# A change to a kernel

A Trainium2 kernel in raw Bass. Each change is traced through the code before it is run; then its result is given, and at the end why.

## The inputs

From the reference program:

~~~python
D_MODEL = 2048
BATCH = 1
SEQ = 256
DEPTH = 1
HEAD_DIM = 128
D_MIX = D_MODEL
GLA_HEADS = D_MIX // 2 // HEAD_DIM
GLA_DK = HEAD_DIM // 2
GLA_DV = HEAD_DIM
GLA_RANK = 16
GLA_TAU = 16.0
GLA_CHUNK = 64
FOX_HEADS = D_MIX // 4 // HEAD_DIM
FOX_BLOCK = 128
MEM_HEADS = 4
MEM_TOKENS = 256
N_OUT_HEADS = GLA_HEADS + FOX_HEADS + MEM_HEADS
D_FF = 4 * D_MODEL
EPS = 1e-6
N_MEM = 256
NSA_HEADS = 16
NSA_GROUPS = 4
NSA_HPG = NSA_HEADS // NSA_GROUPS
HEAD_DIM_2 = 64
NSA_WIDTH = NSA_HEADS * HEAD_DIM_2
KV_WIDTH = NSA_GROUPS * HEAD_DIM_2
CMP_LEN = 32
CMP_STRIDE = 16
CMP_HID = 2 * HEAD_DIM_2
SEL_BLK = 64
SEL_TOPN = 16
WIN = 512
Q_BLK = 128
FORCE_SCORE = 1e4
POOL_WINDOWS = (2, 4, 8, 16)
POOL_GROUPS = 4
POOL_WIDTH = D_MODEL // 2
POOL_GW = POOL_WIDTH // POOL_GROUPS
REL_BUCKETS = 32
REL_MAX_DIST = 2048
X_HEADS = 4
X_HEAD_DIM = 128
X_WIDTH = X_HEADS * X_HEAD_DIM
D_FF_2 = -(-8 * D_MODEL // (3 * 256)) * 256
_drawn_inputs = setup_inputs
def setup_inputs(seed=0):
    out = dict(first_inputs(seed))
    for name, value in second_inputs(seed + 1).items():
        if name != "x":
            out[name + "_2"] = value
    return out
def setup_inputs(seed=0):
    import zlib
    import numpy as np
    out = dict(_drawn_inputs(seed))
    spreads = {}
    factors = {'fox_q_norm_g': 8.0,
     'fox_k_norm_g': 8.0,
     'mem_norm_g': 6.809,
     'mem_q_norm_g': 8.0,
     'mem_k_norm_g': 8.0,
     'out_norm_g': 4.692,
     'mlp_norm_g': 2.924,
     'ln_ffn_post_2': 12.813,
     'cmp_pe_2': 16.68,
     'rel_bias_2': 7.553,
     'ln_mix_pre_2': 8.0,
     'ln_mix_post_2': 8.0,
     'ln_x_pre_2': 8.0,
     'ln_x_post_2': 8.0,
     'ln_mem_2': 8.0,
     'ln_ffn_pre_2': 3.119,
     'pool_scale_2': 8.0}
    for name, (base, spread) in spreads.items():
        noise = np.random.default_rng([zlib.crc32(name.encode()), seed]).standard_normal(out[name].shape)
        drawn = base * np.exp(spread * noise) if base else spread * noise
        out[name] = __import__('jax').numpy.asarray(drawn.astype(out[name].dtype))
    for name, factor in factors.items():
        out[name] = (out[name] * factor).astype(out[name].dtype)
    return out
~~~

## The kernel

This version passes the check below. Parts that the changes do not touch are left out, as marked.

~~~python
from contextlib import ExitStack
import numpy as np
import concourse.bass as bass
from concourse import mybir
F32 = mybir.dt.float32
F32R = mybir.dt.float32r
U32 = mybir.dt.uint32
BF16 = mybir.dt.bfloat16
ACT = mybir.ActivationFunctionType
ALU = mybir.AluOpType
AX = mybir.AxisListType.X
P = 128
S = 256
SB = S // P
D = 2048
KB = D // P
NT = 512
# ... lines 18 to 79 left out
C_MASK = C_PART + 8
# ... lines 81 to 83 left out
def hybrid_blocks_kernel(nc, a, c_base, c_bands, out):
    es = ExitStack()
    with es:
# ... lines 87 to 96 left out
        def sem(name):
            return es.enter_context(nc.semaphore(name))
        raw = sb("raw", [P, SLOTS, CK, NT])
        whi = sb("whi", [P, 4, 2, NT], F32R)
        wlo = sb("wlo", [P, 4, 2, NT], F32R)
# ... lines 102 to 117 left out
        ybuf = sb("ybuf", [P, SB, D], at=proj_at)
# ... lines 119 to 123 left out
        post_gain = sb("post_gain", [P, D], at=proj_at + 16384)
        gained = sb("gained", [P, SB, D], at=spots["mix"])
        whi_last = sb("whi_last", [P, 4, 2, NT], F32R, at=spots["xhi"])
        wlo_last = sb("wlo_last", [P, 4, 2, NT], F32R, at=spots["xlo"])
# ... lines 128 to 131 left out
        uhi2 = sb("uhi2", [P, 4, S], F32R, at=proj_at + 32768)
        ulo2 = sb("ulo2", [P, 4, S], F32R, at=proj_at + 36864)
# ... lines 134 to 154 left out
        pt = sb("pt", [P, 8, 2, P], at=wa + 16384)
# ... lines 156 to 205 left out
        junk2 = sb("junk2", [P, SB * NT], at=base_at + 4 * C_MASK)
# ... lines 207 to 209 left out
        ident = base[:, C_ID:C_ID + P]
        blkmask = base[:, C_BLK:C_BLK + 8]
        ps_a = es.enter_context(nc.psum_tensor("ps_a", [P, 4 * NT], F32))
        ps_b = es.enter_context(nc.psum_tensor("ps_b", [P, 4 * NT], F32))
# ... lines 214 to 219 stand in the diff
            return bank(n)[:, 0:cols].rearrange("p (n s) -> p s n", s=2)
        def streams(v):
            return v.rearrange("p (s n) -> p s n", s=2)
        gates = proj2[:, :, NGL:NU]
        w_loaded = [sem(f"w_loaded{i}") for i in range(SLOTS)]
        cw1_loaded = [sem(f"cw1_loaded{i}") for i in range(2)]
        band_loaded, wpool_loaded = sem("band_loaded"), sem("wpool_loaded")
        hi_done, lo_done, pe_half, evicted = sem("hi_done"), sem("lo_done"), sem("pe_half"), sem("evicted")
        ld = {n: sem(f"ld_{n}") for n in ("ident", "gains", "base", "gw2", "bias", "cmp", "gain", "first", "second")}
        gain_sb, table_in = sem("gain_sb"), sem("table_in")
        feature_squared, feature_summed = sem("feature_squared"), sem("feature_summed")
        first_flat = sem("first_flat")
        flat_hi, flat_lo = sem("flat_hi"), sem("flat_lo")
        flat_loaded = [[sem(f"{n}_flat{j}") for j in range(4)] for n in ("mem", "x")] + [[sem("mem2_flat")] * 4]
        tail_sb, tail_ps = sem("tail_turning"), sem("tail_turned")
        n_sq, n_var, n_std, n_rstd = sem("norm_sq"), sem("norm_var"), sem("norm_std"), sem("norm_rstd")
        t_ps, t_y, t_hi, t_lo = sem("t_ps"), sem("t_y"), sem("t_hi"), sem("t_lo")
        dve_order, act_order = sem("dve_order"), sem("act_order")
        post_sq, post_var, post_std, post_done = sem("post_sq"), sem("post_var"), sem("post_std"), sem("post_done")
        a_tps, a_tsb = sem("att_tps"), sem("att_tsb")
        a_log, a_max, a_exp, a_pps, a_psb, a_o = (
            sem(n) for n in ("att_logits", "att_max", "att_exp", "att_pps", "att_psb", "att_o"))
        gla = {n: sem("gla_" + n) for n in ("turned", "gates", "logs", "d", "e", "q", "k", "zero",
# ... lines 243 to 245 left out
        hn = {n: sem("headnorm_" + n) for n in ("sq", "var", "std", "rstd", "rows")}
        hd = {n: sem("heads_" + n) for n in ("rows", "rowed", "logits", "max", "exp", "turned", "pt", "out", "copied", "sq", "rstd",
                                             "over", "mixed")}
        o_ps, o_hi, o_lo = sem("o_turned"), sem("o_hi"), sem("o_lo")
        u_row_done, u_tps, u_hi, u_lo, d_add = sem("u_row"), sem("u_tps"), sem("u_hi"), sem("u_lo"), sem("down_added")
        row_tile, row_taken = sem("row_tile"), sem("row_taken")
        ns = {n: sem("nsa_" + n) for n in ("dup", "tk", "xpe", "zero", "t2", "t2s", "hid", "gelu", "hidt", "hidr", "kv", "kvs", "t1", "t1s",
                                           "log", "sub", "exp", "gate", "p", "pps", "psb", "oc", "cmp", "yps", "ysb", "pool",
# ... lines 254 to 260 stand in the diff
        at_c, at_q, at_t = 0, 0, 0
        q_after = []
        for name, tiles, chunks in (("memkv", 2, 4), ("in1", 2, 4), ("in1b", T1 - 1, 4), ("wout", 4, 4),
                                    ("mlp", 16, 8), ("in2", T2 - 1, 4), ("tail2", 1, 1), ("in2b", 1, 4), ("br", 8, 2),
                                    ("mixo", 4, 4), ("xk", 1, 4), ("xq", 1, 4), ("xv", 1, 4), ("xo", 4, 1), ("ffn", 11, 12)):
# ... lines 266 to 287 left out
        def _(sp):
            def load(c, src, dst=None, i=None, chunks=0):
                more = 0 if i is None else i
                if c >= SLOTS:
                    sp.wait_ge(lo_done, q_after[c - SLOTS] + more * (2 * chunks))
                d = raw[:, c % SLOTS] if dst is None else dst
                sp.dma_start(d, src).then_inc(w_loaded[c % SLOTS], 16)
# ... lines 295 to 313 left out
            def turned_memory(j):
                sp.dma_start(mem_t[:, 4 * j:4 * j + 4], a["mem_t"][:, 4 * j:4 * j + 4]).then_inc(flat_loaded[0][j], 16)
            sp.dma_start(mem_t[:, 0:2], a["mem_t"][:, 0:2]).then_inc(first_flat, 16)
            sp.dma_start(raw[:, 0, 0:2], rows(w1["memkv"], 0, 2 * P, 0)).then_inc(ld["first"], 16)
            sp.dma_start(mem_t[:, 2:4], a["mem_t"][:, 2:4]).then_inc(flat_loaded[0][0], 16)
            load(0, rows(w1["memkv"], 2 * P, 2 * P, 0), raw[:, 0, 2:4])
            turned_memory(1)
            sp.dma_start(raw[:, 1, 0:2], rows(w1["memkv"], 4 * P, 2 * P, 0)).then_inc(ld["second"], 16)
# ... lines 322 to 353 left out
            sp.wait_ge(pe_half, seg["in2"][1] + 4)
            for kv in range(2):
                sp.dma_start(cw1[kv][:], a["cmp_w1_2"][0, kv].rearrange("(l p) n -> p l n", p=P)).then_inc(cw1_loaded[kv], 16)
            linear("in2", 2, 6)
            sp.wait_ge(ns["hid"], 1)
            sp.dma_start(band[:].rearrange("p b w s -> p (b w s)"), c_bands).then_inc(band_loaded, 16)
# ... lines 360 to 378 left out
            def ffn_in(c, g, i=None):
                for n, w in enumerate((a["w_gate_2"][0], a["w_up_2"][0])):
                    for k in range(4):
                        cols = slice(g * NT, (g + 1) * NT) if i is None else bass.ds(i * NT + g * NT, NT)
# ... lines 383 to 387 left out
            ffn_in(c0 + 8, 1)
            with sp.Fori(0, ng - 2) as i:
                mlp_down(c0 + 16, 0, wd, i, 12)
                ffn_in(c0 + 20, 2, i)
# ... lines 392 to 401 stand in the diff
        s_psq, s_pvar, s_pstd, s_prstd = (small[:, 88 + 2 * n:90 + 2 * n] for n in range(4))
        s_diag = small[:, 16:32]
        s_max, s_sum, s_co, s_neg = small[:, 64:72], small[:, 72:80], small[:, 80:88], small[:, 240:248]
        s_hss, s_hstd, s_hrstd = small[:, 96:128], small[:, 128:160], small[:, 160:192]
# ... lines 406 to 409 left out
        O_PARTS = (slice(8, 12), slice(0, 8), slice(12, 16))
# ... lines 411 to 415 left out
        def branch_part(t, r, b):
            c = r * S if b else 2 * S + r * P
            return slice(c, c + (S if b else P))
# ... lines 419 to 432 left out
        norm_loaded = [None] + [sem(f"{n}_loaded") for n in ("x", "mem2")]
        QUADS = {}
        at = 0
        for name, kb in (("n3", 16), ("n4", 16), ("y1", 16), ("n5", 16), ("n6", 16)):
# ... lines 437 to 459 left out
        def _(act):
            order = [0]
            def link(ins):
                order[0] += 1
                ins.then_inc(act_order, 1)
                act.wait_ge(act_order, order[0])
# ... lines 466 to 471 left out
            def hi(q, i=None, halves=0, chunk=None, kn_=None, cols=NT):
# ... lines 473 to 483 left out
                if kn_ is None:
                    return copy(whi[:, q % 4, :, 0:cols], raw[:, c % SLOTS, 2 * j:2 * j + 2, 0:cols]).then_inc(hi_done, 1)
# ... lines 486 to 495 left out
            def post_squares(t, q_end):
                act.wait_ge(pe_half, q_end)
                if post_tile[0]:
                    act.wait_ge(post_sq, SB * post_tile[0])
                for b in range(SB):
                    nc.scalar.activation(junk2[:, b * NT:(b + 1) * NT], bank(2 * (t % 2) + b), ACT.Square,
                                               accum_out=s_pp[:, 4 * b + post_tile[0] % 4:4 * b + post_tile[0] % 4 + 1]
                                               ).then_inc(post_sq, 1)
# ... lines 504 to 539 left out
            def square_sums(n):
# ... lines 541 to 548 left out
                to = junk_mix if n < 4 else junk3
# ... lines 550 to 597 left out
            def load_post_gain(name):
                act.dma_start(post_gain[:], a[name][0:1, :].to_broadcast([P, D])).then_inc(ld["gain"], 16)
# ... lines 600 to 640 left out
            def exps(ps, half_):
                act.wait_ge(a_max, half_ + 1)
                for y in range(4 * half_, 4 * half_ + 4):
                    ins = nc.scalar.activation(pr[:, y], ps[:, y * S:(y + 1) * S], ACT.Exp, bias=s_neg[:, y:y + 1],
                                               accum_out=s_sum[:, y:y + 1])
                ins.then_inc(a_exp, 1)
            def probs(ps):
# ... lines 648 to 681 left out
            def head_squares(j, b):
# ... lines 683 to 685 left out
                for hh in range(4):
                    y = HEADS[j] + 4 * b + hh
                    ins = nc.scalar.activation(junk_q[:, 4 * b + hh], head_columns(j, b, hh), ACT.Square, scale=s_rstd[:, b:b + 1],
                                               accum_out=s_hss[:, y:y + 1])
# ... lines 690 to 849 left out
            def up_hi(g, i=None, base_=0, to=None, ps=None):
                more = 0 if i is None else i
                act.wait_ge(u_tps, base_ + g + 1 + more)
                to = (uhi if base_ else muhi) if to is None else to
                ps = ps_b[:, 1024:2048] if ps is None else ps
# ... lines 855 to 870 left out
            k0 = 16 + 16 * (ng - 2)
# ... lines 872 to 894 left out
            def sparse(n):
# ... lines 896 to 904 left out
                if n == 32:
                    act.wait_ge(ns["zero"], 1)
                    act.wait_ge(ns["hid"], 1)
                    for kv in range(2):
                        r = slice(kv * HD2, kv * HD2 + NSA_G * N_CMP)
                        nc.scalar.activation(hidt[r], bank(6)[r, 0:P], ACT.Gelu_apprx_tanh).then_inc(ns["gelu"], 1)
# ... lines 911 to 939 left out
                if x is not None:
                    act.wait_ge(nb["pt"], 2 * x + 1)
# ... lines 942 to 944 left out
            def branch_split(g):
# ... lines 946 to 952 left out
                copy(xhi[:, 2 * g:2 * g + 2], src).then_inc(nb["hi"], 1)
# ... lines 954 to 1028 left out
            def gate_hi(k):
# ... lines 1030 to 1032 left out
                copy(whi[:, q % 4], raw[:, c % SLOTS, 2 * (k % 2):2 * (k % 2) + 2]).then_inc(hi_done, 1)
            def values_hi(k):
                act.wait_ge(a_o, 1 + k)
                copy(xhi[:, 2 * k:2 * k + 2], bank(4 + k).rearrange("p (k n) -> p k n", n=S)).then_inc(xa["hi"], 1)
            def row_squares_of(b, t):
                if b:
                    act.wait_ge(pe_half, qx_ + 2 * t + 2)
                else:
                    act.wait_ge(row_tile, t + 1)
                if 4 * b + t:
                    act.wait_ge(post_sq, 8 + 4 * b + t)
                nc.scalar.activation(junk2[:, b * NT:(b + 1) * NT], bank(4 * b + t), ACT.Square,
                                     accum_out=s_pp[:, 4 * b + t:4 * b + t + 1]).then_inc(post_sq, 1)
# ... lines 1046 to 1093 left out
            def gate_rows(g, i=None):
# ... lines 1095 to 1101 left out
                for b in range(SB):
                    nc.scalar.activation(streams(g_row[:, b]), columns(b), ACT.Silu, scale=s_rstd[:, b:b + 1]).then_inc(silu_done, 1)
# ... lines 1104 to 1112 left out
            with act.Fori(0, ng - 2) as i:
                for k in range(24):
                    hi(q0 + 32 + k, i=i, halves=24, chunk=c0 + 16 + k // 2)
# ... lines 1116 to 1118 left out
            k0 = 32 + 24 * (ng - 2)
            def last_hi(k):
                q, c = q0 + k0 + 8 + k, c0 + (k0 + 8 + k) // 2
                act.wait_ge(w_loaded[c % SLOTS], 16 * (loads_before(c) + 1))
                act.wait_ge(pe_half, q0 + k0 if k < 4 else q - 7)
                to = whi_last[:, k] if k < 4 else whi[:, q % 4]
                copy(to, raw[:, c % SLOTS, 2 * (k % 2):2 * (k % 2) + 2]).then_inc(hi_done, 1)
            for k in range(8):
                hi(q0 + k0 + k, chunk=c0 + (k0 + k) // 2)
            last_hi(0)
            up_hi(ng - 1, base_=gbase, to=uhi2, ps=ps_a[:, 0:1024])
            for k in range(1, 8):
# ... lines 1131 to 1143 stand in the diff
        def _(pool):
            def load_rows(n, rows_, src):
                for j in range(4):
                    c = slice(j * NT, (j + 1) * NT)
                    pool.dma_start(rows_[:, :, c], a[src][0].rearrange("(b p) d -> p b d", p=P)[:, :, c]).then_inc(norm_loaded[n], 16)
            def load_flat(n, src):
                for j in range(4):
                    c = slice(4 * j, 4 * j + 4)
# ... lines 1152 to 1220 left out
        def _(dve):
            order = [0]
            V = nc.vector
            def link(ins):
                order[0] += 1
                ins.then_inc(dve_order, 1)
                dve.wait_ge(dve_order, order[0])
            def lo(q, i=None, halves=0, chunk=None, kn_=None, cols=NT):
# ... lines 1229 to 1231 left out
                if kn_ is None:
                    return V.tensor_tensor(wlo[:, q % 4, :, 0:cols], raw[:, c % SLOTS, 2 * j:2 * j + 2, 0:cols],
                                           whi[:, q % 4, :, 0:cols].bitcast(F32), ALU.subtract).then_inc(lo_done, 1)
                n = kn_ * KB // 2
                return V.tensor_tensor(wlo[:, q % 4].rearrange("p k n -> p (k n)")[:, 0:n],
                                       raw[:, c % SLOTS].rearrange("p k n -> p (k n)")[:, j * n:(j + 1) * n],
                                       whi[:, q % 4].rearrange("p k n -> p (k n)")[:, 0:n].bitcast(F32),
                                       ALU.subtract).then_inc(lo_done, 1)
# ... lines 1240 to 1292 left out
            def tail(nth, name, n, before, proj, c1, ahead=None):
# ... lines 1294 to 1302 left out
                V.tensor_copy(stage_t[0:n, 0, 0:S], bank(2 * (t0 % 2))[0:n, 0:S]).then_inc(tail_sb, 1)
# ... lines 1304 to 1307 left out
            def row_scale(n):
                dve.wait_ge(n_sq, n + 1)
                V.tensor_scalar(s_var, s_sq, 1.0 / D, EPS, ALU.mult, ALU.add).then_inc(n_var, 1)
# ... lines 1311 to 1317 left out
            def turned_rows(quads, j, gain):
                t0 = QUADS[quads][0]
                for k in range(2 * j, 2 * j + 2):
# ... lines 1321 to 1324 left out
                    ps = bank(4 + (t0 + k + 2) % 4)
# ... lines 1326 to 1373 left out
            def post_gained(n):
                def evict(t, tile):
                    dve.wait_ge(ld["gain"], 16 * (n + 1))
                    for b in range(SB):
                        dve.wait_ge(post_sq, SB * (4 * n + t) + b + 1)
# ... lines 1379 to 1425 left out
            for j in range(4):
                some("memkv", 12 + j, 13 + j)
                flat_pair(1, j)
                if j == 0:
                    dve.wait_ge(n_sq, 1)
                    V.tensor_scalar(s_var, bank(4)[:, 0:SB], 1.0 / D, EPS, ALU.mult, ALU.add).then_inc(n_var, 1)
# ... lines 1432 to 1437 left out
            def products(x, y, width, out_, blocks=range(SB)):
                for b in blocks:
                    for hh in range(512 // width):
                        c = slice(hh * width, (hh + 1) * width)
                        ins = V.tensor_tensor_reduce(squares[:, b, c], x[:, b, c], y[:, b, c], 1.0, 0.0, ALU.mult, ALU.add,
                                                     accum_out=out_[:, b * (512 // width) + hh:b * (512 // width) + hh + 1])
# ... lines 1444 to 1446 left out
            def head_norm(c):
                V.tensor_scalar(s_hss[:, c], s_hss[:, c], 1.0 / HD, EPS, ALU.mult, ALU.add).then_inc(hn["var"], 1)
# ... lines 1449 to 1481 left out
            def head_maxima(m, to):
# ... lines 1483 to 1487 left out
                if m <= 2:
                    for y in range(first, first + 4):
                        b = y % 2
                        keys = S if b else P
                        ins = V.tensor_tensor_reduce(to[:, y, 0:keys], head_ps(y)[:, 0:keys],
                                                     base[:, C_CAUSAL + b * S:C_CAUSAL + b * S + keys], 1.0, 3 * NEG, ALU.add, ALU.max,
                                                     accum_out=s_max[:, y:y + 1])
# ... lines 1495 to 1505 left out
            def head_var(c):
# ... lines 1507 to 1509 left out
                V.tensor_scalar(ss, ss, 1.0 / HD, EPS, ALU.mult, ALU.add).then_inc(hn["var"], 1)
# ... lines 1511 to 1521 left out
            def gla_sparse(n):
# ... lines 1523 to 1530 left out
                if n == 4:
                    dve.wait_ge(n_sq, 2)
                    V.tensor_scalar(s_var, s_sq, 1.0 / D, EPS, ALU.mult, ALU.add).then_inc(n_var, 1)
# ... lines 1534 to 1543 left out
                if n == 21:
                    dve.wait_ge(gla["turned"], GAPS_TURNED)
                    V.tensor_copy(gat[:], bank(4)[0:GLA_RANK, 0:S]).then_inc(gla["gates"], 1)
                    V.tensor_scalar(fct[:, 0], bank(5)[0:FOX_ROWS, 0:S], fbias[:, 0:1], None, ALU.add).then_inc(gla["gates"], 1)
# ... lines 1548 to 1582 left out
                if n == 37:
# ... lines 1584 to 1592 left out
                    V.scalar_tensor_tensor(fc_parts[:, 0], fct[:, 2], third, fct[:, 0], ALU.mult, ALU.add).then_inc(gla["gates"], 1)
# ... lines 1594 to 1646 left out
            for n in range(-2, 98):
                name, k, cols = in1_slot(n)
                lo(seg[name][1] + k, chunk=seg[name][0] + k // 2, cols=cols)
# ... lines 1650 to 1661 left out
            def maxima(ps):
                dve.wait_ge(a_log, 1)
                for half_ in range(2):
                    c = slice(4 * half_, 4 * half_ + 4)
# ... lines 1666 to 1673 stand in the diff
                    for b in range(SB):
                        d = streams(dst[:, b, t * NT:(t + 1) * NT])
                        ins = V.tensor_tensor(d, d, columns(2 * (tile % 2) + b), ALU.add)
                    ins.then_inc(sem_, 1)
# ... lines 1678 to 1702 left out
            def up_lo(g, i=None, base_=0, pair=None, ps=None):
# ... lines 1704 to 1706 left out
                ps = ps_b[:, 1024:2048] if ps is None else ps
# ... lines 1708 to 1710 left out
            def down_add(dst, t, q, i=None, per=16, first=False, n0=0, banks=2):
# ... lines 1712 to 1714 left out
                for b in range(SB):
                    ps = columns((banks[t % 2] if isinstance(banks, tuple) else banks + 2 * (t % 2)) + b)
# ... lines 1717 to 1739 left out
            k0 = 16 + 16 * (ng - 2)
# ... lines 1741 to 1778 left out
            def branch_maxima(x):
                for t in range(2):
                    dve.wait_ge(nb["logits"], 2 * x + t + 1)
                    for r in range(2):
                        for b in range(SB):
                            y = branch_row(x, t, r, b)
                            ins = V.tensor_tensor_reduce(branch_prob(t, r, b), branch_logits(t, r, b),
                                                         bias[:, 2 * x + t, (0 if b else P):S], 1.0, 3 * NEG, ALU.add, ALU.max,
                                                         accum_out=s_bmax[:, y:y + 1])
# ... lines 1788 to 1790 left out
            def weights(x):
# ... lines 1792 to 1799 left out
                for t in range(2):
# ... lines 1801 to 1805 left out
                    ins.then_inc(nb["scaled"], 1)
# ... lines 1807 to 1817 left out
            def sparse(n):
# ... lines 1819 to 1871 left out
                if n == 58:
                    dve.wait_ge(ns["pps"], 1)
                    V.tensor_copy(pct[:].rearrange("p b x n -> p (b x n)"), bank(5)).then_inc(ns["psb"], 1)
# ... lines 1875 to 1885 left out
                if x is not None:
# ... lines 1887 to 1889 left out
                    V.tensor_tensor(att_o[:, x], head_out_ps(), att_o[:, x], ALU.add).then_inc(nb["y"], 1)
                x = pair_at(n, 8)
                if x is not None:
                    dve.wait_ge(nb["pt"], 2 * x + 2)
# ... lines 1894 to 1900 left out
            def branch_split(g):
                dve.wait_ge(nb["hi"], g + 1)
                src = att_o[:, 2 * g:2 * g + 2] if g < 4 else yt[g // 2 - 2][:, 2 * (g % 2):2 * (g % 2) + 2]
                V.tensor_tensor(xlo[:, 2 * g:2 * g + 2], src, xhi[:, 2 * g:2 * g + 2].bitcast(F32), ALU.subtract).then_inc(nb["lo"], 1)
# ... lines 1905 to 1915 left out
            for k in range(8):
# ... lines 1917 to 1921 left out
                if k == 2:
                    dve.wait_ge(pe_half, qt_ + 2)
                    V.tensor_copy(stage_t[0:TAIL2, 0, 0:S], bank(2 * (tt % 2))[0:TAIL2, 0:S]).then_inc(tail_sb, 1)
# ... lines 1925 to 2008 left out
            for half_ in range(2):
                c = slice(4 * half_, 4 * half_ + 4)
                dve.wait_ge(a_exp, half_ + 1)
                link(V.reciprocal(s_co[:, c], s_sum[:, c]))
                for y in range(4 * half_, 4 * half_ + 4):
# ... lines 2014 to 2023 stand in the diff
                dve.wait_ge(hi_done, q + 1)
                x, low = xo_weights(q, k)
                V.tensor_tensor(low, raw[:, c % SLOTS, 2 * (k % 2):2 * (k % 2) + 2], x.bitcast(F32), ALU.subtract).then_inc(lo_done, 1)
            def values_lo(k):
                dve.wait_ge(xa["hi"], k + 1)
                V.tensor_tensor(xlo[:, 2 * k:2 * k + 2], bank(4 + k).rearrange("p (k n) -> p k n", n=S),
                                xhi[:, 2 * k:2 * k + 2].bitcast(F32), ALU.subtract).then_inc(xa["lo"], 1)
            def row_gained(b, t):
                dve.wait_ge(ld["gain"], 16 * 2)
                dve.wait_ge(post_sq, 8 + 4 * b + t + 1)
                ins = V.tensor_tensor(streams(ybuf[:, b, t * NT:(t + 1) * NT]), columns(4 * b + t),
                                      streams(post_gain[:, t * NT:(t + 1) * NT]), ALU.mult)
# ... lines 2036 to 2039 left out
            def row_norm(b):
                dve.wait_ge(post_sq, 8 + 4 * b + 4)
                link(V.reduce_sum(s_psq[:, b:b + 1], s_pp[:, 4 * b:4 * b + 4], axis=AX))
                V.tensor_scalar(s_pvar[:, b:b + 1], s_psq[:, b:b + 1], 1.0 / D, EPS, ALU.mult, ALU.add).then_inc(post_var, 1)
# ... lines 2044 to 2114 left out
            for k in range(24):
# ... lines 2116 to 2118 left out
                if k in (4, 6, 8, 10):
                    down_add(ybuf, k // 2 - 2, q0 + 32 + k - 2, first=True, banks=4)
                if k == 18:
                    up_lo(1, base_=gbase)
            with dve.Fori(1, ng - 2) as i:
                for k in range(24):
                    lo(q0 + 32 + k, i, 24, chunk=c0 + 16 + k // 2)
                    if k == 2:
                        up_rows(1, i)
                    if k in (4, 6, 8, 10):
                        t = k // 2 - 2
                        down_add(ybuf, t, q0 + 32 + k - 2, i, 24, n0=dbase + t - 3, banks=4)
                    if k == 18:
                        up_lo(1, i, gbase)
            k0 = 32 + 24 * (ng - 2)
            def last_lo(k):
                q, c = q0 + k0 + 8 + k, c0 + (k0 + 8 + k) // 2
                dve.wait_ge(hi_done, q + 1)
                to, x = (wlo_last[:, k], whi_last[:, k]) if k < 4 else (wlo[:, q % 4], whi[:, q % 4])
                V.tensor_tensor(to, raw[:, c % SLOTS, 2 * (k % 2):2 * (k % 2) + 2], x.bitcast(F32), ALU.subtract).then_inc(lo_done, 1)
            def last_sum(b, t):
# ... lines 2140 to 2157 stand in the diff
                if k < 8:
                    lo(q0 + k0 + k, chunk=c0 + (k0 + k) // 2)
                else:
                    last_lo(k - 8)
                if k == 2:
                    up_rows(ng - 1)
                if k in (4, 6, 8):
                    t = k // 2 - 2
                    down_add(ybuf, t, q0 + k0 + k - 2, n0=dbase + 4 * (ng - 2) + t - 3, banks=4)
                if k == 10:
                    down_add(ybuf, 3, q0 + k0 + 8, n0=dbase + 4 * (ng - 2), banks=4)
                if k == 8:
                    up_lo(ng - 1, base_=gbase, pair=(uhi2, ulo2), ps=ps_a[:, 0:1024])
# ... lines 2171 to 2174 left out
            last_gain(0, 0)
            last_sum(0, 2)
            last_gain(0, 1)
            last_gain(0, 2)
# ... lines 2179 to 2188 stand in the diff
            mm = nc.tensor.matmul
            def half(q, banks, kbs, first, last, i=None, halves=0, xh=None, xl=None, cols=NT):
                xh, xl = (xhi, xlo) if xh is None else (xh, xl)
                more = 0 if i is None else i
                pe.wait_ge(lo_done, q + 1 + more * halves)
                w0, w1_ = whi[:, q % 4], wlo[:, q % 4]
                for j, kb in enumerate(kbs):
                    for b in range(SB):
                        o = bank(banks[b])[:, 0:cols]
                        low = xl[kb // 8] if isinstance(xl, tuple) else xl
                        x0, x1 = xh[:, kb, b * P:(b + 1) * P], low[:, kb, b * P:(b + 1) * P]
                        m0, m1 = walked(w0[:, j, 0:cols]), walked(w1_[:, j, 0:cols])
                        mm(o, x0, m0, start=first and j == 0, stop=False)
                        mm(o, x0, m1, start=False, stop=False)
                        ins = mm(o, x1, m0, start=False, stop=last and j == len(kbs) - 1)
# ... lines 2204 to 2224 left out
            def tail(name, n, halves=range(2)):
# ... lines 2226 to 2229 left out
                for k in halves:
                    q = q0 + k
                    pe.wait_ge(lo_done, q + 1)
                    w0, w1_ = (w[:, q % 4].rearrange("p k n -> p (k n)")[:, 0:8 * n].rearrange("p (k n) -> p k n", n=n) for w in (whi, wlo))
                    for j in range(8):
                        x0, x1 = xhi[:, 8 * k + j], xlo[:, 8 * k + j]
# ... lines 2236 to 2332 left out
            def head_weigh(m, src, v):
                pe.wait_ge(hd["pt"], 2 * m)
# ... lines 2335 to 2345 left out
            def gla_sparse(n):
# ... lines 2347 to 2394 left out
                if n == 59:
                    pe.wait_ge(hd["pt"], 1)
# ... lines 2397 to 2417 left out
                if n == 76:
                    pe.wait_ge(hd["pt"], 3)
# ... lines 2420 to 2476 left out
            def u_transposes(g, i=None, base_=0, ps=None):
# ... lines 2478 to 2482 left out
                ps = ps_b[:, 1024:2048] if ps is None else ps
# ... lines 2484 to 2512 left out
            k0 = 16 + 16 * (ng - 2)
# ... lines 2514 to 2534 left out
            def branch_qk(x):
                for t in range(2):
# ... lines 2537 to 2540 left out
                    mm(ps_b[:, c + 2 * S:c + 3 * S], nqt[r, x, 0:P], k[:, :, 0:P], start=True, stop=True).then_inc(nb["logits"], 1)
            def branch_turn(x):
                for t in range(2):
                    pe.wait_ge(nb["scaled"], 2 * x + t + 1)
# ... lines 2545 to 2549 left out
                    ins.then_inc(nb["pt"], 1)
# ... lines 2551 to 2567 left out
            def sparse(n):
# ... lines 2569 to 2594 left out
                if n == 32:
                    pe.wait_ge(ns["gelu"], 2)
                    nc.tensor.transpose(bank(7)[:, 0:P], hidt[:], ident).then_inc(ns["hidt"], 1)
# ... lines 2598 to 2674 left out
            def split_done(j):
                pe.wait_ge(nb["lo"], j + 1)
# ... lines 2677 to 2692 left out
            def transposes_of(ps, qs, ks):
                for n, src in enumerate((qs, ks)):
                    for x in range(4):
                        for b in range(SB):
                            ins = nc.tensor.transpose(ps[:, n * 1024 + x * S + b * P:n * 1024 + x * S + (b + 1) * P],
                                                      src[:, b, x * P:(x + 1) * P], ident)
                ins.then_inc(a_tps, 1)
            def logits(ps):
                pe.wait_ge(a_tsb, 1)
                for hh in range(4):
                    for b in range(SB):
# ... lines 2704 to 2713 stand in the diff
            def residual_rows(j):
                pe.wait_ge(post_done, 2 * (j + 1))
            pe.wait_ge(flat_lo, 24)
            tile("xk", 0, x=(x2hi, x2lo), behind={4 + j: (lambda j=j: turn_group("n5", h, residual_rows, j)) for j in range(4)})
# ... lines 2718 to 2720 left out
                if k % 2 == 0:
                    pe.wait_ge(t_lo, QUADS["n5"][0] + k + 2)
                half(q0 + k, (2 * (t0 % 2), 2 * (t0 % 2) + 1), (2 * k, 2 * k + 1), k == 0, k == 7)
            def rows_turned():
# ... lines 2725 to 2736 stand in the diff
                if hh % 2:
                    ins.then_inc(a_o, 1)
            def half_rows(q, weights, b, o, kbs, first, last):
                pe.wait_ge(lo_done, q + 1)
                w0, w1_ = weights
                for j, kb in enumerate(kbs):
                    x0, x1 = xhi[:, kb, b * P:(b + 1) * P], xlo[:, kb, b * P:(b + 1) * P]
                    m0, m1 = walked(w0[:, j]), walked(w1_[:, j])
                    mm(o, x0, m0, start=first and j == 0, stop=False)
                    mm(o, x0, m1, start=False, stop=False)
                    ins = mm(o, x1, m0, start=False, stop=last and j == 1)
# ... lines 2748 to 2750 left out
            def row_turn(b, j):
                pe.wait_ge(post_done, 8 + 4 * b + j + 1)
                for kb, _, ps in row_quad(b, j):
                    ins = nc.tensor.transpose(ps, h[:, b, kb * P:(kb + 1) * P], ident)
# ... lines 2755 to 2758 left out
            for n in range(8):
                if n < 2:
                    pe.wait_ge(xa["lo"], n + 1)
                ins = half_rows(q0 + n, xo_weights(q0 + n, n), 0, bank(n // 2), (2 * (n % 2), 2 * (n % 2) + 1), n % 2 == 0, n % 2 == 1)
                if n % 2:
                    ins.then_inc(row_tile, 1)
# ... lines 2765 to 2826 left out
            k0 = 32 + 24 * (ng - 2)
            pe.wait_ge(u_lo, gbase + ng - 1)
            for t in range(4):
                if t == 2:
                    u_transposes(ng - 1, base_=gbase, ps=ps_a[:, 0:1024])
                down_tile(q0 + k0 + 2 * t, t, dbase + 4 * (ng - 2) + t - 1, banks=4)
            pe.wait_ge(u_lo, gbase + ng)
            pe.wait_ge(silu_done, sbase + 2 * ng)
            for b in range(SB):
                if b:
# ... lines 2837 to 2854 stand in the diff
_GAINS = ["attn_norm_g", "mem_norm_g", "mlp_norm_g", "ln_mix_pre_2", "ln_x_pre_2", "ln_mem_2", "ln_ffn_pre_2", "out_norm_g",
          "gla_a_b", "fox_q_norm_g", "fox_k_norm_g", "mem_q_norm_g", "mem_k_norm_g", "pool_scale_2"]
def laid_out(inputs, index):
    flat = {n + "_t": np.asarray(inputs[n])[0].reshape(S, KB, P).transpose(2, 1, 0) for n in ("x", "mem", "mem_2")}
    flat["gains_t"] = np.concatenate([np.asarray(inputs[n]).reshape(-1, P) for n in _GAINS]).T
# ... lines 2860 to 2873 left out
def kernel(**inputs):
# ... lines 2875 to 2879 left out
    values = {name: np.ascontiguousarray(inputs[name]) for name in _INS}
# ... lines 2881 to 2892 left out
~~~

## The check

Each version is built for the chip and then run in the instruction-level simulator with its race detector on. The run must end, and the outputs must be finite and agree with the reference within bounds. A version can fail by a data race, a semaphore race, a deadlock, NaN or inf, wrong values, a read of memory that it has not written, or a refusal by the build. The simulator fills memory that was never written with NaN and refuses most reads of bytes that still belong to an earlier tile.

## Change 1, to the kernel above

~~~diff
--- before.py
+++ after.py
@@ -214,6 +214,9 @@
         def bank(n):
             t = ps_a if n < 4 else ps_b
             return t[:, (n % 4) * NT:(n % 4 + 1) * NT]
+        def row_pieces(b):
+            starts = (0, 512, 1024, 1536, 1792, 2048) if b else (0, 512, 1024, 1536, 2048)
+            return [slice(*c) for c in zip(starts, starts[1:])]
         def walked(v):
             return v.rearrange("p (s n) -> p n s", s=2)
         def columns(n, cols=NT):
@@ -254,7 +257,7 @@
                                            "pooled")}
         nb = {n: sem("branch_" + n) for n in ("logits", "max", "exp", "scaled", "pt", "pt_act", "pt_dve", "pv", "y", "hi", "lo")}
         merge_gate, y1_done = sem("merge_gate"), sem("y1_done")
-        xa = {n: sem("xattn_" + n) for n in ("scaled", "values", "hi", "lo")}
+        xa = {n: sem("xattn_" + n) for n in ("scaled", "values", "probs", "hi", "lo")}
         silu_done = sem("silu_done")
         stored = sem("stored")
         seg = {}
@@ -392,10 +395,10 @@
             mlp_down(c0 + 12 * ng - 8, ng - 2, wd)
             mlp_down(c0 + 12 * ng - 4, ng - 1, wd)
             for b in range(SB):
-                for t in range(4):
+                for t, c in enumerate(row_pieces(b)):
                     sp.wait_ge(post_done, 16 + 4 * b + t + 1)
-                    sp.dma_start(out[0, b * P:(b + 1) * P, t * NT:(t + 1) * NT], h[:, b, t * NT:(t + 1) * NT]).then_inc(stored, 16)
-            sp.wait_ge(stored, 16 * SB * 4)
+                    sp.dma_start(out[0, b * P:(b + 1) * P, c], h[:, b, c]).then_inc(stored, 16)
+            sp.wait_ge(stored, 16 * (SB * 4 + 1))
         s_rstd2 = small[:, 250:252]
         s_sq, s_var, s_std, s_rstd = (small[:, 2 * n:2 * n + 2] for n in range(4))
         s_pp = small[:, 8:16]
@@ -1131,13 +1134,15 @@
                 last_hi(k)
             load_sqrt()
             for b in range(SB):
-                for t in range(4):
+                for t, c in enumerate(row_pieces(b)):
                     n = 4 * b + t
                     act.wait_ge(row_taken, n + 1)
                     if n > 1:
                         act.wait_ge(post_sq, 16 + n - 1)
-                    nc.scalar.activation(junk2[:, (n % 2) * NT:(n % 2 + 1) * NT], ybuf[:, b, t * NT:(t + 1) * NT], ACT.Square,
-                                         accum_out=s_pp[:, n:n + 1]).then_inc(post_sq, 1)
+                    to = (n % 2) * NT
+                    y = n if b == 0 else (4, 5, 6, 3, 7)[t]
+                    nc.scalar.activation(junk2[:, to:to + c.stop - c.start], ybuf[:, b, c], ACT.Square,
+                                         accum_out=s_pp[:, y:y + 1]).then_inc(post_sq, 1)
                 act.wait_ge(post_var, 4 + b)
                 nc.scalar.activation(s_pstd[:, b:b + 1], s_pvar[:, b:b + 1], ACT.Sqrt).then_inc(post_std, 1)
         @block.gpsimd
@@ -1666,8 +1671,8 @@
                     link(V.reduce_max(s_max[:, c], ps[:, half_ * 1024:(half_ + 1) * 1024].rearrange("p (y k) -> p y k", k=S), axis=AX))
                     V.tensor_scalar(s_neg[:, c], s_max[:, c], -1.0, None, ALU.mult).then_inc(a_max, 1)
             def turned_probs(ps):
-                dve.wait_ge(a_pps, 1)
-                V.tensor_copy(pt[:, 4:8], ps[:, 1024:2048].rearrange("p (x k n) -> p x k n", k=2, n=P)).then_inc(a_psb, 1)
+                dve.wait_ge(a_pps, 2)
+                V.tensor_copy(pt[:, 4:8], ps[:, 1024:2048].rearrange("p (x k n) -> p x k n", k=2, n=P)).then_inc(xa["probs"], 1)
             def add_to(dst, sem_):
                 def evict(t, tile):
                     dve.wait_ge(norm_loaded[1], 128)
@@ -2014,10 +2019,10 @@
                     ins = V.tensor_scalar(pr[:, y], pr[:, y], s_co[:, y:y + 1], None, ALU.mult)
                 ins.then_inc(xa["scaled"], 1)
             ahead_of("xo")
-            turned_probs(ps_b)
             dve.wait_ge(pe_half, q_end("xv"))
             V.tensor_scalar(streams(xkv[:, 1, 512:1024]), columns(2 * (seg["xv"][2] % 2) + 1), s_rstd2[:, 1:2], None, ALU.mult
                             ).then_inc(xa["values"], 1)
+            turned_probs(ps_b)
             cx, qx_, tx = seg["xo"]
             def xo_lo(k):
                 q, c = qx_ + k, cx + k // 2
@@ -2140,18 +2145,26 @@
                 dve.wait_ge(row_tile, 4 + 4 * b + t + 1)
                 d = streams(ybuf[:, b, t * NT:(t + 1) * NT])
                 V.tensor_tensor(d, d, columns((2, 3, 0, 1)[t] if b == 0 else 4 + t), ALU.add).then_inc(row_taken, 1)
+            def last_piece(n):
+                dve.wait_ge(row_tile, 12 + n)
+                c = slice(256 * n, 256 * n + 256)
+                d = streams(ybuf[:, 1, 3 * NT:4 * NT][:, c])
+                V.tensor_tensor(d, d, bank(7)[:, c].rearrange("p (n s) -> p s n", s=2), ALU.add).then_inc(row_taken, 1)
+            def piece_gain(n):
+                dve.wait_ge(row_taken, 8 + n)
+                c = slice(3 * NT + 256 * n, 3 * NT + 256 * n + 256)
+                return V.tensor_tensor(gained[:, 1, c], ybuf[:, 1, c], post_gain[:, c], ALU.mult)
             def last_gain(b, t):
                 dve.wait_ge(row_taken, 4 * b + t + 1)
                 c = slice(t * NT, (t + 1) * NT)
                 return V.tensor_tensor(gained[:, b, c], ybuf[:, b, c], post_gain[:, c], ALU.mult)
             def last_rows(b):
-                dve.wait_ge(post_sq, 16 + 4 * b + 4)
-                link(V.reduce_sum(s_psq[:, b:b + 1], s_pp[:, 4 * b:4 * b + 4], axis=AX))
+                dve.wait_ge(post_sq, 16 + 5 * b + 4)
+                link(V.reduce_sum(s_psq[:, b:b + 1], s_pp[:, 3 * b:5 * b + 4 - b], axis=AX))
                 V.tensor_scalar(s_pvar[:, b:b + 1], s_psq[:, b:b + 1], 1.0 / D, EPS, ALU.mult, ALU.add).then_inc(post_var, 1)
                 dve.wait_ge(post_std, 4 + b)
                 link(V.reciprocal(s_prstd[:, b:b + 1], s_pstd[:, b:b + 1]))
-                for t in range(4):
-                    c = slice(t * NT, (t + 1) * NT)
+                for c in row_pieces(b):
                     V.scalar_tensor_tensor(h[:, b, c], gained[:, b, c], s_prstd[:, b:b + 1], h[:, b, c], ALU.mult,
                                            ALU.add).then_inc(post_done, 1)
             for k in range(16):
@@ -2179,10 +2192,13 @@
             last_sum(0, 3)
             link(last_gain(0, 3))
             last_rows(0)
-            for t in range(4):
+            for t in range(3):
                 last_sum(1, t)
-                ins = last_gain(1, t)
-            link(ins)
+                last_gain(1, t)
+            last_piece(0)
+            piece_gain(0)
+            last_piece(1)
+            link(piece_gain(1))
             last_rows(1)
         @block.tensor
         def _(pe):
@@ -2704,10 +2720,9 @@
                         y = 2 * hh + b
                         ins = mm(ps[:, y * S:(y + 1) * S], qt[:, hh, b * P:(b + 1) * P], kt[:, hh, 0:S], start=True, stop=True)
                 return ins
-            def turn(ps):
-                for y in range(8):
-                    if y % 4 == 0:
-                        pe.wait_ge(xa["scaled"], y // 4 + 1)
+            def turn(ps, half_):
+                pe.wait_ge(xa["scaled"], half_ + 1)
+                for y in range(4 * half_, 4 * half_ + 4):
                     for k in range(2):
                         ins = nc.tensor.transpose(ps[:, y * S + k * P:y * S + (k + 1) * P], pr[:, y, k * P:(k + 1) * P], ident)
                 ins.then_inc(a_pps, 1)
@@ -2725,12 +2740,15 @@
                 pe.wait_ge(evicted, seg["xv"][2])
                 transposes_of(ps_b, qx, xkv)
             def rows_weighed():
-                turn(ps_b)
+                turn(ps_b, 0)
             tile("xv", 0, x=(x2hi, x2lo), behind={1: rows_turned, 2: lambda: logits(ps_b).then_inc(a_log, 1), 6: rows_weighed})
-            pe.wait_ge(a_psb, 2)
+            turn(ps_b, 1)
+            pe.wait_ge(a_psb, 1)
             pe.wait_ge(evicted, seg["xo"][2])
             pe.wait_ge(xa["values"], 1)
             for hh in range(4):
+                if hh == 2:
+                    pe.wait_ge(xa["probs"], 1)
                 for k in range(SB):
                     ins = mm(ps_b[:, hh * S:(hh + 1) * S], xkv[:, k, 512 + hh * HD:512 + (hh + 1) * HD], pt[:, 2 * hh:2 * hh + 2, k],
                              start=k == 0, stop=k == 1)
@@ -2837,18 +2855,19 @@
                     pe.wait_ge(d_add, dbase + 4 * (ng - 1))
                 for t in range(4):
                     o = bank((2, 3, 0, 1)[t] if b == 0 else 4 + t)
-                    for k in range(2 * t, 2 * t + 2):
-                        q = q0 + k0 + 8 + k
-                        pe.wait_ge(lo_done, q + 1)
-                        w0, w1_ = (whi_last[:, k], wlo_last[:, k]) if k < 4 else (whi[:, q % 4], wlo[:, q % 4])
-                        for j in range(2):
-                            kb = 2 * (k % 2) + j
-                            x0, x1 = uhi2[:, kb, b * P:(b + 1) * P], ulo2[:, kb, b * P:(b + 1) * P]
-                            m0, m1 = walked(w0[:, j]), walked(w1_[:, j])
-                            mm(o, x0, m0, start=kb == 0, stop=False)
-                            mm(o, x0, m1, start=False, stop=False)
-                            ins = mm(o, x1, m0, start=False, stop=kb == 3)
-                    ins.then_inc(row_tile, 1)
+                    for c in ((0, 256), (256, 512)) if (b, t) == (1, 3) else ((0, 512),):
+                        for k in range(2 * t, 2 * t + 2):
+                            q = q0 + k0 + 8 + k
+                            pe.wait_ge(lo_done, q + 1)
+                            w0, w1_ = (whi_last[:, k], wlo_last[:, k]) if k < 4 else (whi[:, q % 4], wlo[:, q % 4])
+                            for j in range(2):
+                                kb = 2 * (k % 2) + j
+                                x0, x1 = uhi2[:, kb, b * P:(b + 1) * P], ulo2[:, kb, b * P:(b + 1) * P]
+                                m0, m1 = walked(w0[:, j, c[0]:c[1]]), walked(w1_[:, j, c[0]:c[1]])
+                                mm(o[:, c[0]:c[1]], x0, m0, start=kb == 0, stop=False)
+                                mm(o[:, c[0]:c[1]], x0, m1, start=False, stop=False)
+                                ins = mm(o[:, c[0]:c[1]], x1, m0, start=False, stop=kb == 3)
+                        ins.then_inc(row_tile, 1)
 _INS = ["x", "mem", "w_in", "gla_a_w2", "fox_f_b", "w_mem_kv", "w_out", "w_up", "w_down", "mem_2", "ln_mix_post_2", "ln_x_post_2",
         "ln_ffn_post_2", "w_in_2", "cmp_w1_2", "w_pool_2", "w_br_attn_2", "w_br_pool_2", "w_mix_out_2",
         "w_xq_2", "w_xkv_2", "w_xo_2", "w_gate_2", "w_up_2", "w_down_2"]
~~~

### Trace

1. Hunks in order.
- `row_pieces(b)`: 4 slices for b=0; for b=1, 5 slices, the last two being 1536:1792 and 1792:2048.
- `xa`: gains semaphore `probs`.
- sync: final stores go by piece; the final wait becomes 16*9.
- scalar: final squares go by piece; `s_pp` columns for b=1 are 4,5,6,3,7.
- `turned_probs`: waits `a_pps` 2 and increments `xa["probs"]`.
- vector: `turned_probs` moves behind the `xkv` values eviction.
- vector: `last_piece` and `piece_gain` are new; `last_rows` has new counts.
- vector tail: three `last_sum`, then two pieces.
- tensor: `turn` is split into halves, with the `a_psb` wait 2→1 and a `probs` wait at hh=2.
- tensor end: tile (1,3) in bank 7 is computed as two 256-column pieces, each incrementing `row_tile`.

2. Split of `turn`. Half 0 waits `scaled` 1, writes y=0..3 into ps_b columns 0:1024 (banks 4,5) and makes `a_pps` 1. Half 1 waits `scaled` 2, writes columns 1024:2048 (banks 6,7) and makes `a_pps` 2. Could half 1 overwrite logits still being read? `scaled` 2 follows `dve.wait_ge(a_exp, 2)`, so the exps of banks 6,7 are finished. Half 0 is covered by `a_exp` 1 in the same way.

3. `pt` readers. hh=0,1 read pt[0:4], which the scalar `probs` writes; its body is left out. Formerly `a_psb` 2 was that increment plus vector's. With vector's moved to `xa["probs"]`, 1 remains. hh=2 reads pt[4:6] and hh=3 reads pt[6:8], behind `pe.wait_ge(xa["probs"], 1)`. Outputs for hh=0..3 land in banks 4 and 5, whose old contents ACT has taken by `a_psb` 1. Vector reads banks 6,7, so no bank is shared at that point.

4. Cycle in the moved block? Vector: scale both halves, `ahead_of("xo")`, wait for the xv end, evict values, then wait `a_pps` 2. Tensor: xv tile with half 0 inside, then half 1 needing `scaled` 2, which vector has already issued. Tensor then waits for `values`, which vector gives without needing `a_pps`. No cycle shows in the printed lines. The later b=1 xo tiles use banks 6,7 only after the `probs` wait, so the copy is finished.

5. Counts at the tail. `row_tile`: 4 after xo's b=0 row, 8 after the final b=0, then 9,10,11 for b=1 t=0..2, 12 for piece 0, 13 for piece 1. `last_sum(1,2)` waits 4+4+2+1=11, and `last_piece(n)` waits 12 and 13. `row_taken`: 4, then 5,6,7, then 8 and 9. `piece_gain(0)` waits 8 and `piece_gain(1)` waits 9. Scalar's n=7 waits 8 and n=8 waits 9. `post_sq`: 16+4 for b=0, 16+9=25 for b=1, and `last_rows(1)` waits 16+5+4=25. `post_done`: 16+4+5=25, matching sync's last wait 16+4+4+1=25. `stored`: 9*16=144. All agree.

6. `s_pp` column 3. For b=1 the sum reads `3*1 : 5+4-1` = 3:8, columns 3..7, all written by 4,5,6,3,7. Could ACT's write of column 3 hit the b=0 reduction of 0:4? ACT waits `post_var` 4 between rows, and that increment follows the linked reduce, so the write is ordered. For b=0 the slice is 0:4. `junk2` halves: n=8 uses half 0, last used by n=6, behind `post_sq` 16+7, which covers squares up to n=6.

7. Layout of the pieces. `walked(w0[:, j, 0:256])` sends columns in order n then s with s=2, n=128. `last_piece` reads bank 7 columns 0:256 as "(n s) -> s n" and adds into `streams` of the same 256 ybuf columns. Both sides interleave over 128, so the values match. Each piece starts its group with `start=kb == 0`. The second start clears the written bits of all of bank 7, but piece 0 is already complete and its data stays, so the accumulation is right.

8. Who touches bank 7 between `row_tile` 12 and 13? Tensor, after piece 0:
`ins.then_inc(row_tile, 1)`, then straight into c=(256,512), with `pe.wait_ge(lo_done, q + 1)` for k=6,7. These are the same q values already passed for piece 0, so they hold nothing. It issues 12 matmuls into `o[:, 256:512]` of bank(7), all 128 partitions.
Vector: `dve.wait_ge(row_tile, 12)` and then a `tensor_tensor` reading `bank(7)[:, 0:256]`, all 128 partitions.

9. Does anything order that read against piece 1's matmuls? The read starts once piece 0 has completed; the tensor loop holds no wait on `row_taken` at that point. Vector waits 12, not 13. So the TensorE write and the VectorE read share one bank and all four quadrants, unordered. The columns are disjoint, but the Trainium skill's PSUM page states that a TensorE write against a VectorE read in one bank × quadrant collides even at disjoint columns, raising an error and returning wrong read data. Could vector be late enough on every schedule? It may be busy with `last_gain(1, 2)`, but no line forces that.

10. Did earlier code ever do this? Formerly bank 7 was read only after its single `row_tile` increment, with no further write to it. Elsewhere reads of one bank are kept apart: `row_gained` waits `post_sq` before reading `columns(4 * b + t)`, though it uses no result of the squares. That wait also keeps ACT's and vector's reads of one bank apart. The new pair has no such line.

11. Remaining spots. Slots: `gained[:, 1, c]` and `h` use the same bytes as before. The last `link(piece_gain(1))` covers earlier gains under the in-order vector queue just as `link(ins)` did. Engines and operands are legal: fp32 PSUM read by vector, one PSUM input.

12. Ranking. Semaphore counts, layouts and `s_pp` columns close. The open fault is the bank 7 overlap between piece 1's matmuls and `last_piece(0)`; it is a conflict by ordering whatever the timing. The forecast is that the race detector reports a PSUM bank conflict there; the remaining doubt is whether it works by bank or only by overlapping bytes.

Verdict before the run: it fails with a data race (chance of passing: 14 in 100).

### Result

The version failed with a data race.

~~~text
PsumBankConflict: PSUM bank conflict (core 0): DVE READ(ps_b) and the earlier PE WRITE(ps_b) both use PSUM bank 7, partitions 0-31, and nothing orders them: the earlier instruction is PE instruction #11743 and engine DVE is only synchronized with PE instructions through #11731.
Prior Instruction I-14169 :  PE Matmult out=[dt.float32@ps_b_set+1792:[[2048, 128], [1, 256]]] in=[dt.float32r@whi_50_set+1792:[[4096, 128], [1, 128], [128, 2]], dt.float32r@ulo2_80_set+896:[[1024, 128], [1, 128]]] start_tensor_calc=False stop_tensor_calc=True tile_size=(128, 128) tile_position=(0, 0)  update:S[row_tile]++1
Current Instruction I-5839 : DVE TensorTensor wait:S[row_tile]>=12 out=[dt.float32@ybuf_65_set+3584:[[4096, 128], [1, 256]]] in=[dt.float32@ybuf_65_set+3584:[[4096, 128], [1, 256]], dt.float32@ps_b_set+1536:[[2048, 128], [1, 2], [2, 128]]] op=AluOpType.add  update:S[row_taken]++1
~~~

## Trying a fix

Steps 8 and 9 found it: I-5839 is `last_piece(0)`, released at `row_tile` 12, and I-14169 is piece 1's last matmul, both in bank 7. The pieces need separate banks; bank 2 is free once `row_taken` reaches 1, and waiting for piece 0's read would serialise them.

~~~diff
--- before.py
+++ after.py
@@ -2150,5 +2150,5 @@
                 c = slice(256 * n, 256 * n + 256)
                 d = streams(ybuf[:, 1, 3 * NT:4 * NT][:, c])
-                V.tensor_tensor(d, d, bank(7)[:, c].rearrange("p (n s) -> p s n", s=2), ALU.add).then_inc(row_taken, 1)
+                V.tensor_tensor(d, d, bank((7, 2)[n])[:, c].rearrange("p (n s) -> p s n", s=2), ALU.add).then_inc(row_taken, 1)
             def piece_gain(n):
                 dve.wait_ge(row_taken, 8 + n)
@@ -2857,4 +2857,7 @@
                     o = bank((2, 3, 0, 1)[t] if b == 0 else 4 + t)
                     for c in ((0, 256), (256, 512)) if (b, t) == (1, 3) else ((0, 512),):
+                        if c[0]:
+                            pe.wait_ge(row_taken, 1)
+                            o = bank(2)
                         for k in range(2 * t, 2 * t + 2):
                             q = q0 + k0 + 8 + k
~~~

Piece 1 now writes and is read in bank 2, so piece 0's read of bank 7 has no later matmul beside it. Bank 2's last use is tile (0, 0), whose read raises `row_taken` to 1; that read waits for `row_tile` 5, which the tensor engine gives earlier, and for nothing that piece 1 gives, so no cycle arises. All counts stay. The remaining risk is a second fault hidden by this one, in the final squares or stores, where the traced counts close. Chance of passing: 90 in 100.

The patched version passed the check.

The run confirms that no bank conflict or other fault is left in the simulator; the patched version was not run on a chip. The patch cures the fault: both pieces stay, and bank 7 takes no write after piece 0. It gives up no overlap between piece 0's read and piece 1's matmuls. The wait for `row_taken` 1 orders piece 1 only behind `last_sum(0, 0)`. Neither hunk was tested alone.

## Why change 1 failed

The message shows the deciding conditions: one bank, one 32-partition quadrant and no order between two engines, even though the columns it prints are disjoint. Before the change, `last_sum(1, 3)` also waited `row_tile` 12, but that single increment followed bank 7's last write. The Trainium skill's PSUM page reports an error and mostly wrong read data on trn2 when such accesses overlap in time, so a run on a chip could end with that error and wrong values. The failing version was not run on a chip.

The trace in hindsight. The forecast before the run was right, and steps 8 and 9 decided it. The result settles step 12's doubt whether the detector goes by bank or by overlapping bytes: it goes by bank. Step 3 rests partly on the left-out body of `probs` for the first `a_psb` increment, and step 4 covers printed lines alone; the patched version keeps those parts and meets no fault there in the simulator.

To carry over. When one PSUM tile is cut into pieces so that its reader can start sooner, check whether TensorE is still writing the next piece into the same bank: disjoint columns do not separate the two engines, so pieces that lie in the same 32-partition quadrants need different banks or an ordering wait.
